# A change to a kernel

A Trainium2 kernel in raw Bass for eight cores. Each change is traced through the code before it is run; then its result is given, and at the end why.

## The reference

~~~python
import jax, jax.numpy as jnp
from jax import lax
import numpy as np
D_MODEL = 1024
BATCH = 8
SEQ = 2048
DEPTH = 2
DEC_BATCH = 128
DEC_SEQ = 1
PAST_LEN = 16384
PAGE_SIZE = 128
N_MIXERS = 2
N_POOL_LAYERS = (DEPTH + N_MIXERS - 1) // N_MIXERS
N_CONV_LAYERS = DEPTH // N_MIXERS
POOL_WINDOWS = (2, 4, 8, 16)
N_POOL_GROUPS = len(POOL_WINDOWS)
POOL_GROUP = D_MODEL // N_POOL_GROUPS
POOL_STATE = max(POOL_WINDOWS) - 1
CONV_WIDTH = 3
CONV_STATE = CONV_WIDTH - 1
D_CONV = D_MODEL
D_FF = 4 * D_MODEL
N_MEM = 256
MEM_HEADS = 4
MEM_HEAD_DIM = D_MODEL // MEM_HEADS
EPS = 1e-6
kernel_name = "hybrid_pool_shortconv_memxattn_step"
def rmsnorm(x, g):
    xf = x.astype(jnp.float32)
    y = xf * lax.rsqrt(jnp.mean(xf * xf, axis=-1, keepdims=True) + EPS)
    return (y * g.astype(jnp.float32)).astype(x.dtype)
def pool_mixer(u, prev, start_pos, w_pool, scale):
    b, t, d = u.shape
    ext = jnp.concatenate([prev, u], axis=1)
    c = jnp.cumsum(ext.astype(jnp.float32), axis=1)
    c = jnp.pad(c, ((0, 0), (1, 0), (0, 0)))
    end = c[:, POOL_STATE + 1:POOL_STATE + 1 + t]
    pos = start_pos + jnp.arange(t)
    means = []
    for g, w in enumerate(POOL_WINDOWS):
        sl = slice(g * POOL_GROUP, (g + 1) * POOL_GROUP)
        begin = c[:, POOL_STATE + 1 - w:POOL_STATE + 1 - w + t, sl]
        cnt = jnp.minimum(pos + 1, w).astype(jnp.float32)[None, :, None]
        means.append((end[..., sl] - begin) / cnt)
    pooled = jnp.concatenate(means, axis=-1) - u.astype(jnp.float32)
    pooled = pooled.reshape(b, t, N_POOL_GROUPS, POOL_GROUP).astype(u.dtype)
    y = jnp.einsum('btgc,gce->btge', pooled, w_pool).reshape(b, t, d)
    return y * scale, ext[:, -POOL_STATE:]
def conv_mixer(u, prev, w_in, w_conv, w_out):
    t = u.shape[1]
    bch = jnp.einsum('btd,de->bte', u, w_in)
    gate_b, gate_c, h = jnp.split(bch, 3, axis=-1)
    ext = jnp.concatenate([prev, gate_c * h], axis=1)
    conv = ext[:, 0:t] * w_conv[0]
    for k in range(1, CONV_WIDTH):
        conv = conv + ext[:, k:k + t] * w_conv[k]
    y = jnp.einsum('bte,ed->btd', gate_b * conv, w_out)
    return y, ext[:, -CONV_STATE:]
def mem_kv(mem, g_mem, w_kv):
    b, n, _ = mem.shape
    kv = jnp.einsum('bnd,de->bne', rmsnorm(mem, g_mem), w_kv)
    k, v = jnp.split(kv, 2, axis=-1)
    return (k.reshape(b, n, MEM_HEADS, MEM_HEAD_DIM), v.reshape(b, n, MEM_HEADS, MEM_HEAD_DIM))
def mem_attend(u, k, v, w_q, w_o):
    b, t, d = u.shape
    q = jnp.einsum('btd,de->bte', u, w_q).reshape(b, t, MEM_HEADS, MEM_HEAD_DIM)
    s = jnp.einsum('bthd,bnhd->bhtn', q, k).astype(jnp.float32) * (MEM_HEAD_DIM ** -0.5)
    p = jax.nn.softmax(s, axis=-1).astype(v.dtype)
    o = jnp.einsum('bhtn,bnhd->bthd', p, v).reshape(b, t, d)
    return jnp.einsum('btd,de->bte', o, w_o)
def sq_relu_mlp(u, w_up, w_down):
    h = jax.nn.relu(jnp.einsum('btd,df->btf', u, w_up))
    return jnp.einsum('btf,fd->btd', h * h, w_down)
def trunk(x, pool_prev, conv_prev, mem_k, mem_v, start_pos,
          g_mix, g_attn, g_ffn, g_final, w_pool, pool_scale,
          w_conv_in, w_conv, w_conv_out, w_q, w_o, w_up, w_down):
    new_pool, new_conv = [], []
    for i in range(DEPTH):
        j = i // N_MIXERS
        u = rmsnorm(x, g_mix[i])
        if i % N_MIXERS == 0:
            y, st = pool_mixer(u, pool_prev[j], start_pos, w_pool[j], pool_scale[j])
            new_pool.append(st)
        else:
            y, st = conv_mixer(u, conv_prev[j], w_conv_in[j], w_conv[j], w_conv_out[j])
            new_conv.append(st)
        x = x + y
        x = x + mem_attend(rmsnorm(x, g_attn[i]), mem_k[i], mem_v[i], w_q[i], w_o[i])
        x = x + sq_relu_mlp(rmsnorm(x, g_ffn[i]), w_up[i], w_down[i])
    return rmsnorm(x, g_final), jnp.stack(new_pool), jnp.stack(new_conv)
def setup_inputs(seed: int = 0) -> dict:
    key = jax.random.key(seed)
    ks = jax.random.split(key, 24)
    f32 = jnp.float32
    nrm = lambda k, shape, s: jax.random.normal(k, shape, f32) * s
    gain = lambda k, shape: 1.0 + 0.05 * jax.random.normal(k, shape, f32)
    mem_shape = (DEPTH, DEC_BATCH, N_MEM, MEM_HEADS, MEM_HEAD_DIM)
    return {
        "x_prompt": nrm(ks[0], (BATCH, SEQ, D_MODEL), 1.0),
        "x_sample": nrm(ks[1], (DEC_BATCH, DEC_SEQ, D_MODEL), 1.0),
        "state_pool": nrm(ks[2], (N_POOL_LAYERS, DEC_BATCH, POOL_STATE, D_MODEL), 1.0),
        "state_conv": nrm(ks[3], (N_CONV_LAYERS, DEC_BATCH, CONV_STATE, D_CONV), 1.0),
        "cache_mem_k": nrm(ks[4], mem_shape, 1.0),
        "cache_mem_v": nrm(ks[5], mem_shape, 1.0),
        "mem_prompt": nrm(ks[6], (BATCH, N_MEM, D_MODEL), 1.0),
        "g_mix": gain(ks[7], (DEPTH, D_MODEL)),
        "g_attn": gain(ks[8], (DEPTH, D_MODEL)),
        "g_mem": gain(ks[9], (DEPTH, D_MODEL)),
        "g_ffn": gain(ks[10], (DEPTH, D_MODEL)),
        "g_final": gain(ks[11], (D_MODEL,)),
        "w_pool": nrm(ks[12], (N_POOL_LAYERS, N_POOL_GROUPS, POOL_GROUP, POOL_GROUP), POOL_GROUP ** -0.5),
        "pool_scale": 0.5 + 0.1 * jax.random.normal(ks[13], (N_POOL_LAYERS, D_MODEL), f32),
        "w_conv_in": nrm(ks[14], (N_CONV_LAYERS, D_MODEL, 3 * D_CONV), D_MODEL ** -0.5),
        "w_conv": nrm(ks[15], (N_CONV_LAYERS, CONV_WIDTH, D_CONV), CONV_WIDTH ** -0.5),
        "w_conv_out": nrm(ks[16], (N_CONV_LAYERS, D_CONV, D_MODEL), D_CONV ** -0.5),
        "w_q": nrm(ks[17], (DEPTH, D_MODEL, D_MODEL), D_MODEL ** -0.5),
        "w_kv": nrm(ks[18], (DEPTH, D_MODEL, 2 * D_MODEL), D_MODEL ** -0.5),
        "w_o": nrm(ks[19], (DEPTH, D_MODEL, D_MODEL), D_MODEL ** -0.5),
        "w_up": nrm(ks[20], (DEPTH, D_MODEL, D_FF), D_MODEL ** -0.5),
        "w_down": nrm(ks[21], (DEPTH, D_FF, D_MODEL), D_FF ** -0.5),
    }
def reference(x_prompt, x_sample, state_pool, state_conv, cache_mem_k, cache_mem_v, mem_prompt,
              g_mix, g_attn, g_mem, g_ffn, g_final, w_pool, pool_scale,
              w_conv_in, w_conv, w_conv_out, w_q, w_kv, w_o, w_up, w_down):
    kvs = [mem_kv(mem_prompt, g_mem[i], w_kv[i]) for i in range(DEPTH)]
    mem_k_prompt = jnp.stack([kv[0] for kv in kvs])
    mem_v_prompt = jnp.stack([kv[1] for kv in kvs])
    b = x_prompt.shape[0]
    pool0 = jnp.zeros((N_POOL_LAYERS, b, POOL_STATE, D_MODEL), x_prompt.dtype)
    conv0 = jnp.zeros((N_CONV_LAYERS, b, CONV_STATE, D_CONV), x_prompt.dtype)
    y_prompt, new_pool_prompt, new_conv_prompt = trunk(
        x_prompt, pool0, conv0, mem_k_prompt, mem_v_prompt, 0,
        g_mix, g_attn, g_ffn, g_final, w_pool, pool_scale,
        w_conv_in, w_conv, w_conv_out, w_q, w_o, w_up, w_down)
    y_sample, new_pool_sample, new_conv_sample = trunk(
        x_sample, state_pool, state_conv, cache_mem_k, cache_mem_v, PAST_LEN,
        g_mix, g_attn, g_ffn, g_final, w_pool, pool_scale,
        w_conv_in, w_conv, w_conv_out, w_q, w_o, w_up, w_down)
    return (y_prompt, y_sample, new_pool_prompt, new_conv_prompt, mem_k_prompt, mem_v_prompt,
            new_pool_sample, new_conv_sample)
~~~

## The kernel

This version passes the check below. Parts that the changes do not touch are left out, as marked.

~~~python
import contextlib
from bisect import bisect_right
import numpy as np
import concourse.bass as bass
import concourse.mybir as mybir
from concourse.bass_utils import run_bass_kernel_spmd
F32 = mybir.dt.float32
BF16 = mybir.dt.bfloat16
AF = mybir.ActivationFunctionType
ALU = mybir.AluOpType
AX = mybir.AxisListType
PE, ACT, DVE, POOL, SP = "pe", "act", "dve", "pool", "sp"
# ... lines 13 to 22 left out
TILES = [(0, 416, 416, 0), (416, 416, 416, 0), (832, 416, 416, 0), (1248, 416, 416, 0), (1664, 400, 384, 16)]
NT = len(TILES)
TW = 416
# ... lines 26 to 28 left out
TAIL = 128
POOL_WINDOWS = (2, 4, 8, 16)
N_ATT_S = (7, 8)
class V:
    __slots__ = ("ap", "ivs", "excl")
    def __init__(self, ap, ivs, excl=False):
        self.ap, self.ivs, self.excl = ap, ivs, excl
# ... lines 36 to 45 left out
class Tracker:
# ... lines 47 to 56 left out
    def access(self, lo, hi, op, write, deps):
        i = self._split(lo)
        j = self._split(hi)
        for s in self.segs[i:j]:
            if s.w is not None and not (write and (s.rc or s.rd)):
# ... lines 62 to 71 left out
class Prog:
# ... lines 73 to 77 left out
    def add(self, eng, kind, fn, reads, writes, chan=None, after=()):
        op = Op()
        op.eng, op.kind, op.fn, op.chan = eng, kind, fn, chan
# ... lines 81 to 83 left out
        for v in reads:
            for lo, hi in v.ivs:
                self.tr.access(lo, hi, op, v.excl, deps)
        for v in writes:
            for lo, hi in v.ivs:
# ... lines 89 to 114 left out
def build_program():
# ... lines 116 to 152 left out
    PS = es.enter_context(nc.psum_tensor("PS", [128, 8, 512], F32))
    def DV(ap):
        return V(ap, [])
    class T:
        def __init__(self, off, dt, shape):
# ... lines 158 to 168 left out
            elif len(shape) == 3:
# ... lines 170 to 176 left out
        def __call__(self, *idx, p=None):
            idx = list(idx) + [slice(None)] * (len(self.shape) - len(idx))
            rng = []
            for i, d in zip(idx, self.shape):
                if isinstance(i, int):
                    rng.append((i, i + 1))
                else:
                    a = 0 if i.start is None else i.start
                    b = d if i.stop is None else i.stop
                    assert 0 <= a < b <= d, (idx, self.shape)
                    rng.append((a, b))
            key = (slice(None) if p is None else slice(p[0], p[1]),) + tuple(idx)
# ... lines 189 to 192 left out
            ivs = []
            def rec(dim, base):
                if dim == k - 1:
# ... lines 196 to 198 left out
                    ivs.append((self.off + lo * self.esz, self.off + hi * self.esz))
# ... lines 200 to 203 left out
            return V(ap, ivs)
    def sl(a, b):
        return slice(a, b)
    def PSv(bank, a, b, m=128):
        return V(PS[0:m, bank, a:b], [(PSB + bank * 2048, PSB + (bank + 1) * 2048)], excl=True)
    def PSr(bank, pat, m=128, **kw):
        return V(PS[0:m, bank, :].rearrange(pat, **kw), [(PSB + bank * 2048, PSB + (bank + 1) * 2048)], excl=True)
    def PSr2(bank):
        return V(PS[:, bank, 0:NCH * NS].rearrange("p (c b) -> p c b", c=NCH), PSv(bank, 0, 1).ivs, True)
    bank_ctr = [0]
    bank_mod = [7]
    def nxt():
        b = bank_ctr[0] % bank_mod[0]
        bank_ctr[0] += 1
        return b
    top = [0]
    def palloc(dt, shape):
        t = T(top[0], dt, shape)
# ... lines 222 to 225 left out
    U3 = [palloc(BF16, [NCH, TW]) for _ in range(NT)]
# ... lines 227 to 230 left out
    ONESB = palloc(BF16, [128])
# ... lines 232 to 236 left out
    OB = T(QS.off, BF16, [256])
# ... lines 238 to 243 left out
    class Scratch:
        def __init__(self, at=SCR0):
            self.top = at
        def alloc(self, dt, shape):
            t = T(self.top, dt, shape)
# ... lines 249 to 254 left out
    def mmx(out, lhsT, rhs, start, stop, is_transpose=False):
        P.add(PE, "c", lambda e, o=out.ap, l=lhsT.ap, r=rhs.ap: e.matmul(out=o, lhsT=l, rhs=r, start=start, stop=stop,
                                                                   is_transpose=is_transpose, skip_group_check=True),
              [lhsT, rhs], [out])
    def tp(out, in_, ident):
        P.add(PE, "c", lambda e, o=out.ap, i=in_.ap, d=ident.ap: e.transpose(out=o, in_=i, identity=d), [in_, ident], [out])
    def dot(out, in0, in1, acc):
        P.add(DVE, "c", lambda e, o=out.ap, a=in0.ap, b=in1.ap, c=acc.ap: e.scalar_tensor_tensor(
            out=o, in0=a, scalar=1.0, in1=b, op0=ALU.mult, op1=ALU.mult, accum_out=c), [in0, in1], [acc])
# ... lines 264 to 267 left out
    def act(out, in_, func, scale=1.0, bias=0.0):
        rd = [in_]
        sc = scale
        if isinstance(scale, V):
            rd.append(scale)
            sc = scale.ap
        P.add(ACT, "c", lambda e, o=out.ap, i=in_.ap: e.activation(out=o, in_=i, func=func, bias=bias, scale=sc), rd, [out])
    def stt(out, in0, scalar, in1, op0, op1, eng=DVE):
        rd = [in0, in1]
        sc = scalar
        if isinstance(scalar, V):
# ... lines 279 to 282 left out
    def tt(out, in0, in1, op, eng=DVE):
        P.add(eng, "c", lambda e, o=out.ap, a=in0.ap, b=in1.ap: e.tensor_tensor(out=o, in0=a, in1=b, op=op), [in0, in1], [out])
    def tsc(out, in0, s1, op0, eng=DVE):
        rd = [in0]
        sc = s1
        if isinstance(s1, V):
# ... lines 289 to 291 left out
    def cp(out, in_, eng=DVE):
        if eng == ACT:
            P.add(ACT, "c", lambda e, o=out.ap, i=in_.ap: e.copy(out=o, in_=i), [in_], [out])
        else:
            P.add(eng, "c", lambda e, o=out.ap, i=in_.ap: e.tensor_copy(out=o, in_=i), [in_], [out])
    def red(out, in_, eng=DVE):
        P.add(eng, "c", lambda e, o=out.ap, i=in_.ap: e.tensor_reduce(out=o, in_=i, axis=AX.X, op=ALU.add), [in_], [out])
    def memset(out, val, eng=DVE):
        P.add(eng, "c", lambda e, o=out.ap: e.memset(o, val), [], [out])
    def dma(q, out, in_, chan, after=()):
# ... lines 302 to 323 left out
    def claim(name, at=None):
        i = slot_free.pop(0) if at is None else at
        if at is not None:
# ... lines 327 to 332 left out
    USLOT = [T(U3OFF + i * NCH * D * 2, BF16, [NCH, D]) for i in range(2)]
# ... lines 334 to 336 left out
    def load(name, at=None):
# ... lines 338 to 340 left out
    def load_slowly(name):
        pieces.extend((name, kc) for kc in range(NCH))
# ... lines 343 to 351 left out
    memset(ONESB(), 1.0)
    memset(HALO(), 0.0)
    BUF = [T(SCRB + i * NCH * TW * 2, BF16, [NCH, TW]) for i in range(4)]
# ... lines 355 to 363 left out
    def norm_p(ti, U, RSTD, n=None):
        n = n or TILES[ti][1]
        bk = nxt()
        for i in range(2):
            for h in range(4):
                mmx(V(PS[32 * h:32 * h + 32, bk, 0:n], PSv(bk, 0, 1).ivs, True), ONESB(sl(0, 32)), U(4 * i + h, sl(0, n)), i == 0, i == 1)
        hi, lo = [T(RSTD.off + i * n * 2, BF16, [n]) for i in range(2)]
        cp(hi(), PSv(bk, 0, n), eng=ACT)
        tt(lo(), PSv(bk, 0, n), hi(), ALU.subtract)
    def norm_r(ti, U, RSTD, n=None):
        n = n or TILES[ti][1]
        bk = nxt()
        for i in range(2):
            mm(PSv(bk, 0, n), ONESB(), T(RSTD.off + i * n * 2, BF16, [n])(), i == 0, i == 1)
        act(PSv(bk, 0, n), PSv(bk, 0, n), AF.Ln, scale=1.0 / (32 * D), bias=EPS)
        act(RSTD(sl(0, n)), PSv(bk, 0, n), AF.Exp, scale=-0.5)
    def norm_s(ti, grow, U, RSTD, n=None, cs=range(NCH)):
        c0 = TILES[ti][0]
        n = n or TILES[ti][1]
        for c in cs:
            stt(U(c, sl(0, n)), X(c, sl(c0, c0 + n)), G(c, sl(grow, grow + 1)), RSTD(sl(0, n)), ALU.mult, ALU.mult)
# ... lines 385 to 387 left out
    def project(Wt, memn, dst, st, od, k, chan):
        bk = nxt()
# ... lines 390 to 393 left out
        cp(st(), PSv(bk, 0, 2 * NMEM), eng=ACT)
        cp(dst, V(st.ap.rearrange("p (j n) -> p j n", j=2), st().ivs), eng=DVE)
        dma(SP, DV(od[2 * k * 128:(2 * k + 2) * 128, :].rearrange("(j p) n -> p j n", p=128)),
            V(st.ap.rearrange("p (j n) -> p j n", j=2), st().ivs), chan)
    def prelude():
# ... lines 399 to 407 left out
        assert su.top <= U3OFF + U3_BYTES - TW * 4
        GV2 = T(ST[0].off, F32, [D])
        b1, b3 = Scratch(BUF[1].off), Scratch(BUF[3].off)
        XSR, UCB = b1.alloc(F32, [D]), b1.alloc(BF16, [D])
        UF = T(BUF[2].off, F32, [D])
        SCB = T(BUF[3].off, F32, [4, 256])
        STB = [b3.alloc(BF16, [D]) for _ in range(2)]
        UTM += [b3.alloc(BF16, [D]), T(BUF[2].off + UF.nbytes, BF16, [D])]
        PLS = b3.alloc(BF16, [NCH, NS])
        assert b3.top <= BUF[3].off + BUF[3].nbytes and b1.top <= BUF[1].off + BUF[1].nbytes
        STAT = T(SCRB + 4 * NCH * TW * 2, F32, [3, 20])
# ... lines 419 to 421 left out
        XB = XB[0:2] + [T(BUF[i].off, F32, [D]) for i in range(3)] + XB[2:4]
# ... lines 423 to 428 left out
        MEMN1 = T(GBC.off, BF16, [NCH, NMEM])
# ... lines 430 to 438 left out
        def rstd(i, p=None):
            act(st_(1, i, p), st_(0, i, p), AF.Ln, scale=1.0 / D, bias=EPS)
            act(st_(2, i, p), st_(1, i, p), AF.Exp, scale=-0.5)
        memset(STAT(), 1.0)
        act(st_(0, 19), st_(0, 18), AF.Exp)
# ... lines 444 to 456 left out
        cp(IDB(), IDF())
        def gains():
            bk = nxt()
            for c in range(NCH):
                tp(PSv(bk, c * 16, c * 16 + NGV), GV2(sl(c * 128, (c + 1) * 128), p=(0, NGV)), V(IDF.ap[0:NGV, 0:NGV], IDF().ivs))
            cp(G(sl(0, NCH), sl(0, NGV)), V(PS[:, bk, 0:128].rearrange("p (c r) -> p c r", c=NCH)[:, :, 0:NGV], PSv(bk, 0, 1).ivs, True))
        def poolw():
            for cc in range(2):
                for g in range(4):
                    stt(WP(cc, g), WPF[cc](g), G(2 * g + cc, sl(R_MIX, R_MIX + 1)), SCB(g), ALU.mult, ALU.mult)
        def weights():
            dma(POOL, SK(), DV(wsrc_sq(wsrc["wk0"])), f"w{slot_of['wk0']}", after=(P.last[ACT],))
        def poolws():
            for cc in range(2):
                tt(WPS(cc), WPF[cc](), SCB(), ALU.mult, eng=POOL)
# ... lines 472 to 474 left out
        def stA(tb):
# ... lines 476 to 478 left out
            tsc(u(), xrow(tb), st_(2, tb), ALU.mult)
        def last_rows():
            tb = 15
            pr = (96, 128)
            stt(UF(p=pr), XB[tb % NXB](p=pr), st_(2, tb, pr), GBC(p=pr), ALU.mult, ALU.mult)
            dma(SP, DV(npp_d), UF(p=(113, 128)), "uf")
        def stB(tb):
            bks = [nxt(), nxt()]
            utm, prev = UTM[tb % 4], UTM[(tb - 1) % 4]
            for c in range(NCH):
                wi = c // 2
                cs = sl(c * 128, (c + 1) * 128)
                bk, o = bks[c // 4], (c % 4) * 128
                b0 = wi * 160
                if tb == 0:
                    mmx(PSv(bk, o + 16, o + 128), utm(cs), BANDS(sl(b0 + 16, b0 + 128)), c % 4 == 0, True)
                    mmx(PSv(bk, o, o + 16), utm(cs), BANDS(sl(b0 + 144, b0 + 160)), False, True)
                else:
                    mmx(PSv(bk, o, o + 128), utm(cs), BANDS(sl(b0, b0 + 128)), c % 4 == 0, False)
                    mmx(PSv(bk, o, o + 16), prev(cs), BANDS(sl(b0 + 128, b0 + 144)), False, True)
            for half in range(2):
                cp(PLB[tb % 2](sl(half * 4, half * 4 + 4)), PSr(bks[half], "p (j t) -> p j t", j=4), eng=(ACT if half and tb % 2 else DVE))
        def stC(tb):
            bks = [nxt(), nxt()]
            pl = PLB[tb % 2]
            for half in range(2):
                for c in range(half * 4, half * 4 + 4):
                    mmx(PSv(bks[half], (c % 4) * 128, (c % 4 + 1) * 128), XB[tb % NXB](sl(c * 128, (c + 1) * 128)), IDF(),
                        c % 4 == 0, False, is_transpose=True)
                for g in range(half * 2, half * 2 + 2):
                    for j in range(2):
                        ec = 2 * g + j
                        out = PSv(bks[half], (ec % 4) * 128, (ec % 4 + 1) * 128)
                        for cc in range(2):
                            mmx(out, WP(cc, g, sl(j * 128, (j + 1) * 128)), pl(2 * g + cc), False, cc == 1)
                cp(X(sl(half * 4, half * 4 + 4), sl(tb * 128, (tb + 1) * 128)),
                   PSr(bks[half], "p (j t) -> p j t", j=4), eng=(ACT if half == 0 else DVE))
# ... lines 516 to 523 left out
        def mem_stats():
            for nb in range(2):
                sumsq(SQJ(), MR[nb](), st_(0, 16 + nb))
                rstd(16 + nb)
                tsc(MR[nb](), MR[nb](), st_(2, 16 + nb), ALU.mult)
        def mem_turn(half):
            bks = [nxt(), nxt()]
            for i in range(2):
                for j in range(2):
                    c = 4 * half + 2 * i + j
                    for nb in range(2):
                        tp(PSv(bks[i], j * 256 + nb * 128, j * 256 + (nb + 1) * 128), MR[nb](sl(c * 128, (c + 1) * 128)), IDF())
            for i in range(2):
                for j in range(2):
                    c = 4 * half + 2 * i + j
                    act(MEMN(c), PSv(bks[i], j * 256, (j + 1) * 256), AF.Copy, scale=G(c, sl(R_MEM, R_MEM + 1)))
                for j in range(2):
                    c = 4 * half + 2 * (1 - i) + j
                    tsc(MEMN1(c), PSv(bks[1 - i], j * 256, (j + 1) * 256), G(c, sl(R_MEM + 1, R_MEM + 2)), ALU.mult)
            if half == 1:
                spill.append(dma(SP, DV(memn_d), V(MEMN1.ap.rearrange("p c n -> p (c n)"), MEMN1().ivs), "spill"))
# ... lines 545 to 549 left out
        def wq_turn(dc):
            wt = WQT[dc % 2]
            for half in range(2):
                bk = nxt()
# ... lines 554 to 556 left out
                cp(wt(sl(half * 4, half * 4 + 4)), PSr(bk, "p (j t) -> p j t", j=4), eng=evac_eng())
        def foldk(dc):
            wt = WQT[dc % 2]
            for hp in range(2):
                bk = nxt()
# ... lines 562 to 565 left out
                cp(SQK(dc, sl(hp * 512, (hp + 1) * 512)), PSv(bk, 0, 512), eng=evac_eng())
        def foldv(h, nb):
            for half in range(2):
                bk = nxt()
# ... lines 570 to 572 left out
                cp(W("vwo0")(2 * h + nb, sl(half * 512, (half + 1) * 512)), PSv(bk, 0, 512), eng=evac_eng())
        P16 = (0, NS)
        def samples_a():
            bk = nxt()
            for c in range(NCH):
                tp(PSv(bk, c * 16, c * 16 + 16), XSR(sl(c * 128, (c + 1) * 128), p=P16), V(IDF.ap[0:NS, 0:NS], IDF().ivs))
            cp(X(sl(0, NCH), sl(SEQ, NTOK)), V(PS[:, bk, 0:128].rearrange("p (c r) -> p c r", c=NCH), PSv(bk, 0, 1).ivs, True))
            sumsq(UCB(p=P16), XSR(p=P16), st_(0, 18, P16))
            rstd(18, P16)
            stt(XSR(p=P16), XSR(p=P16), st_(2, 18, P16), GBC(p=P16), ALU.mult, ALU.mult)
            cp(UCB(p=P16), XSR(p=P16))
            dma(SP, DV(nps_d[:, 14, :]), XSR(p=P16), "ucf")
        def samples_b():
            bk = nxt()
# ... lines 587 to 593 left out
            cp(PLS(), V(PS[:, bk, 0:128].rearrange("p (c b) -> p c b", c=NCH), PSv(bk, 0, 1).ivs, True), eng=ACT)
        def samples_c():
            bk = nxt()
            for g in range(4):
                for j in range(2):
                    ec = 2 * g + j
                    for cc in range(2):
                        mm(PSv(bk, ec * 16, ec * 16 + 16), WPS(cc, g, sl(j * 128, (j + 1) * 128)), PLS(2 * g + cc), cc == 0, cc == 1)
            xv = X(sl(0, NCH), sl(SEQ, NTOK))
            tt(xv, V(PS[:, bk, 0:128].rearrange("p (c b) -> p c b", c=NCH), PSv(bk, 0, 1).ivs, True), xv, ALU.add)
# ... lines 604 to 641 left out
        late.extend(lambda k=k: kv("wv0", mv_d, k) for k in range(4))
        late.extend(lambda h=h, nb=nb: foldv(h, nb) for h in range(4) for nb in range(2))
    RSTDE = T(U3OFF + U3_BYTES - TW * 4, F32, [TW])
    RSTDQ = T(QS.off, F32, [TW])
# ... lines 646 to 648 left out
    def kv1_fill():
        TRK = T(BUF[1].off, BF16, [NCH, NMEM])
        TRV = [T(BUF[1].off + TRK.nbytes, BF16, [4, NMEM]), T(QS.off, BF16, [4, NMEM])]
# ... lines 652 to 654 left out
        def begin():
# ... lines 656 to 660 left out
            dma(SP, V(n.ap.rearrange("p c n -> p (c n)"), n().ivs), DV(memn_d), "memn", after=tuple(spill))
        def kv(name, od, dst, k):
            project(W(name), mem["n"], dst[k // 2](sl(k % 2 * 2, k % 2 * 2 + 2)), mem["st"][k % 2], od[1], k, f"kst{k % 2}")
        def foldk(dc):
            for hp in range(2):
                bk = nxt()
# ... lines 667 to 670 left out
                cp(W("wqk1")(dc, sl(hp * 512, (hp + 1) * 512)), PSv(bk, 0, 512), eng=evac_eng())
        def foldv(h, nb):
            for half in range(2):
                bk = nxt()
# ... lines 675 to 678 left out
                cp(W("vwo1")(2 * h + nb, sl(half * 512, (half + 1) * 512)), PSv(bk, 0, 512), eng=evac_eng())
# ... lines 680 to 685 left out
        trk = [T(TRK.off + hf * 4 * NMEM * 2, BF16, [4, NMEM]) for hf in range(2)]
# ... lines 687 to 694 left out
        def mid_k():
            free("kvx")
            claim("wqk1")
        items.append(mid_k)
# ... lines 699 to 714 left out
    def conv_begin():
        bank_mod[0] = 8
        s2 = Scratch(claim("convx").off)
        conv["gate"] = [s2.alloc(BF16, [NCH, TW]), BUF[2]]
        conv["ch"] = [s2.alloc(F32, [2 + TW]) for _ in range(2)]
# ... lines 720 to 724 left out
        conv["gc"] = [g.alloc(F32, [TW]) for _ in range(2)]
        conv["acc"] = [g.alloc(F32, [TW]) for _ in range(2)]
# ... lines 727 to 730 left out
    def conv_state2():
        STG, SCT = conv["stg"], conv["sct"]
        bk = nxt()
        for c in range(NCH):
            tp(PSv(bk, c * 32, (c + 1) * 32), STG(sl(c * 128, (c + 1) * 128), p=(0, 32)), V(IDF.ap[0:32, 0:32], IDF().ivs))
        cp(SCT(), V(PS[:, bk, 0:256].rearrange("p (c b j) -> p c b j", c=NCH, b=NS), PSv(bk, 0, 1).ivs, True))
    def conv_in(ti, mid):
        c0, n, npmt, ns = TILES[ti]
        last = ti == NT - 1
# ... lines 740 to 742 left out
        for c in range(NCH):
            k = c % 2
            bb, bc_, bh = nxt(), nxt(), nxt()
# ... lines 746 to 748 left out
            cp(GC[k](sl(0, n)), PSv(bc_, 0, n), eng=ACT)
            cp(CH[k](sl(0, 2)), HALO(c))
            tt(CH[k](sl(2, 2 + n)), PSv(bh, 0, n), GC[k](sl(0, n)), ALU.mult)
            act(ACC[k](sl(0, n)), CH[k](sl(2, 2 + n)), AF.Copy, scale=G(c, sl(R_WCONV + 2, R_WCONV + 3)))
            stt(ACC[k](sl(0, npmt)), CH[k](sl(1, 1 + npmt)), G(c, sl(R_WCONV + 1, R_WCONV + 2)), ACC[k](sl(0, npmt)),
                ALU.mult, ALU.add)
            stt(ACC[k](sl(0, npmt)), CH[k](sl(0, npmt)), G(c, sl(R_WCONV + 0, R_WCONV + 1)), ACC[k](sl(0, npmt)),
                ALU.mult, ALU.add)
            if last:
                for j in range(2):
                    stt(ACC[k](sl(npmt, n)), SCT(c, sl(0, NS), 1 - j), G(c, sl(R_WCONV + 1 - j, R_WCONV + 2 - j)),
                        ACC[k](sl(npmt, n)), ALU.mult, ALU.add)
                cp(conv["nc"](c), CH[k](sl(npmt, npmt + 2 + NS)))
            else:
                cp(HALO(c), CH[k](sl(npmt, npmt + 2)))
            tt(gate(c, sl(0, n)), PSv(bb, 0, n), ACC[k](sl(0, n)), ALU.mult)
            mid(c)
    def conv_out(ti):
        c0, n, npmt, ns = TILES[ti]
        Wco, gate = W("cout"), conv["gate"][ti % 2]
        for ec in range(NCH):
            bk = nxt()
            for kc in range(NCH):
                mm(PSv(bk, 0, n), Wco(kc, sl(ec * 128, (ec + 1) * 128)), gate(kc, sl(0, n)), kc == 0, kc == NCH - 1)
            tt(X(ec, sl(c0, c0 + n)), PSv(bk, 0, n), X(ec, sl(c0, c0 + n)), ALU.add)
    def conv_phase():
        conv_begin()
        for ti in range(NT):
            def mid(c, ti=ti):
                if c == 0 and ti:
                    conv_out(ti - 1)
                if ti == 0 and c == 2:
                    conv_state()
                if ti == 1 and c == 1:
                    conv_state2()
                if c == 1 and ti == NT - 1:
                    norm_a(SEQS[1][0], BUF[0], parts=2)
                if c == 2 and 0 < ti < NT - 1:
                    conv_nA(ti + 1)
                if c == (0 if ti == 0 else 2 if ti == NT - 1 else 3):
                    if ti == NT - 1:
                        norm_p(SEQS[1][0], BUF[0], RSTDQ)
                    else:
                        conv_nP(ti + 1)
                if c == (2 if ti == 0 else 3 if ti == NT - 1 else 5):
                    first_norm(1, RSTDQ) if ti == NT - 1 else conv_nB(ti + 1)
            conv_in(ti, mid)
        free("cin_b")
        load("wq1")
    def conv_tail():
        conv_out(NT - 1)
        free("cout")
        load_slowly("up1_0")
    def conv_tail2():
        STG, NCV = conv["stg"], conv["nc"]
        bks = [nxt(), nxt()]
        for c in range(NCH):
            tp(PSv(bks[c // 4], (c % 4) * 128, (c % 4 + 1) * 128, m=2 + NS), NCV(c), IDF())
        for hf in range(2):
            cp(STG(sl(hf * 512, (hf + 1) * 512), p=(0, 2 + NS)), PSv(bks[hf], 0, 512, m=2 + NS), eng=evac_eng())
        dma(SP, DV(ncp_d), STG(p=(0, 2)), "stg0")
        dma(SP, DV(ncs_d[:, 1, :]), STG(p=(2, 2 + NS)), "stg0")
        free("convx")
        load_slowly("dn1_0")
    def attn_phase(l, fill=()):
        bank_ctr[0] = bank_ctr[0] % 8 % 7
        bank_mod[0] = 7
        su = Scratch(U3OFF)
        KSU = [su.alloc(F32, [D]) for _ in range(4)]
# ... lines 818 to 823 stand in the diff
        qst = []
        QBU = [T(QS.off, BF16, [D]), T(U3OFF + 4 * 4096 + 2 * 4160 + 2 * TW * 4, BF16, [D])]
        assert QBU[1].off + QBU[1].nbytes <= RSTDE.off and su.top <= QBU[1].off
        QBA = [QBU[0], T(VWO.off + 2 * 4160, BF16, [D])]
        VSA = [T(VWO.off + i * 4160, BF16, [2, 4, 258]) for i in range(2)]
        WOS = T(WQK.off, BF16, [NCH, D])
        s2 = Scratch(SCRB)
        BT = [s2.alloc(BF16, [NCH, TW]) for _ in range(2)]
        PT = [s2.alloc(BF16, [NCH, TW]) for _ in range(2)]
        RSTDM = T(BT[0].off, F32, [TW])
        R = [T(BT[0].off + (i + 1) * TW * 4, F32, [TW]) for i in range(3)]
        H = [PT[1], PT[0]]
        HS = s2.alloc(BF16, [NCH, NS])
        seq = SEQS[l]
        n_last = TILES[NT - 1][1]
        n_att = N_ATT_S[l]
        OBK = 7
        def stage(b):
            return (KSU, VSU, "u") if b < n_att else (KSA, VSA, "a")
        def N2a(k):
            norm_a(seq[k], BT[k % 2])
        def N2p(k):
            norm_p(seq[k], BT[k % 2], RSTD)
        def N2b(k):
            norm_b(seq[k], R_ATTN + l, BT[k % 2], RSTD)
        def QSAMP():
            Wq = W(f"wq{l}")
            npmt = TILES[NT - 1][2]
            for hf in range(2):
                bk = nxt()
                for kc in range(NCH):
                    mm(PSv(bk, 0, 512, m=NS), BT[1](kc, sl(npmt, npmt + NS)), Wq(kc, sl(hf * 512, (hf + 1) * 512)), kc == 0, kc == NCH - 1)
                cp(QS(sl(hf * 512, (hf + 1) * 512), p=(0, NS)), PSv(bk, 0, 512, m=NS), eng=ACT)
            qst.append(dma(SP, DV(q_d[l]), QS(p=(0, NS)), "qst"))
# ... lines 858 to 864 stand in the diff
                bd = nxt()
                for x in range(2):
                    mm(PSv(bd, 0, n), ONESB(), pt(2 * h + x, sl(0, n)), x == 0, x == 1)
                act(PSv(bd, 0, n), PSv(bd, 0, n), AF.Ln)
# ... lines 869 to 883 stand in the diff
            for ec in range(NCH):
                bk = nxt()
                for m in range(NCH):
                    mm(PSv(bk, 0, n), VWO(m, sl(ec * 128, (ec + 1) * 128)), pt(m, sl(0, n)), m == 0, m == NCH - 1)
                tt(X(ec, sl(c0, c0 + n)), PSv(bk, 0, n), X(ec, sl(c0, c0 + n)), ALU.add)
                mid(ec)
        def SDK(b):
            KS, _, nm = stage(b)
            for x in range(2):
                i = (2 * b + x) % 4
                dma(SP, KS[i](), DV(ck_d[l, b, x * 128:(x + 1) * 128, :]), f"k{nm}{i}")
        def SDQ(b):
            dma(SP, (QBU if b < n_att else QBA)[b % 2](), DV(q_d[l, b:b + 1, :].broadcast_to([128, D])), f"qb{b % 2}", after=tuple(qst))
        def SDV(b):
            _, VS, nm = stage(b)
            v = VS[b % 2]
            for x in range(2):
                memset(v(x, sl(0, 4), sl(256, 257)), 1.0, eng=POOL)
                dma(POOL, v(x, sl(0, 4), sl(0, 256)), DV(cv_d[l, b, x * 128:(x + 1) * 128, :].rearrange("p (h e) -> p h e", h=4)), f"v{nm}{b % 2}")
        def SA(b):
            KS, _, _ = stage(b)
            qb = (QBU if b < n_att else QBA)[b % 2]
            for x in range(2):
                for h in range(4):
                    kv = KS[(2 * b + x) % 4](sl(h * 256, (h + 1) * 256))
                    dot(kv, kv, qb(sl(h * 256, (h + 1) * 256)), SS(b % 4, sl(x * 4 + h, x * 4 + h + 1)))
            memset(PBZ[b % 2](), 0.0, eng=POOL)
        def SE(b):
            act(PBZ[b % 2](sl(0, 8), b), SS(b % 4), AF.Exp, scale=1.0 / 16.0)
        def SB(b):
            _, VS, _ = stage(b)
            for x in range(2):
                for h in range(4):
                    mmx(V(PS[32 * h:32 * h + NS, OBK, 0:257], PSv(OBK, 0, 1).ivs, True), PBZ[b % 2](x * 4 + h),
                        VS[b % 2](x, h, sl(0, 257)), b == 0 and x == 0, b == NS - 1 and x == 1)
        def sample(b):
            last = n_att - 1 if b < n_att else NS - 1
            if b not in (0, n_att):
                SB(b - 1)
            if b < last:
                SDK(b + 1)
                SDV(b + 1)
                SDQ(b + 1)
            SA(b)
        def fin_a():
            for h in range(4):
                p = (32 * h, 32 * h + NS)
                pv = lambda a, b_: V(PS[p[0]:p[1], OBK, a:b_], PSv(OBK, 0, 1).ivs, True)
                recip(RDS(p=p), pv(256, 257))
                tsc(OB(p=p), pv(0, 256), RDS(p=p), ALU.mult)
        def fin_b():
            for h in range(4):
                p = (32 * h, 32 * h + NS)
                bk = nxt()
                for j in range(2):
                    mm(PSv(bk, j * NS, (j + 1) * NS), OB(sl(j * 128, (j + 1) * 128), p=p),
                       V(IDB.ap[p[0]:p[1], p[0]:p[1]], IDB().ivs), True, True)
                cp(OTS(sl(2 * h, 2 * h + 2)), V(PS[:, bk, 0:2 * NS].rearrange("p (j b) -> p j b", j=2), PSv(bk, 0, 1).ivs, True),
                   eng=evac_eng())
        XSM = X(sl(0, NCH), sl(SEQ, NTOK))
        def small(Wt, rhs):
            bk = nxt()
            for ec in range(NCH):
                for kc in range(NCH):
                    mm(PSv(bk, ec * NS, (ec + 1) * NS), Wt(kc, sl(ec * 128, (ec + 1) * 128)), rhs(kc), kc == 0, kc == NCH - 1)
            return bk
        def fin_c():
            tt(XSM, PSr2(small(WOS, OTS)), XSM, ALU.add)
            act(HS(), XSM, AF.Square)
        U4 = U3[NT - 1]
        npm = TILES[NT - 1][2]
        def fin_n():
            bk = nxt()
            for c in range(NCH):
                mm(PSv(bk, 0, NS), ONESB(), HS(c), c == 0, c == NCH - 1)
            act(PSv(bk, 0, NS), PSv(bk, 0, NS), AF.Ln, scale=1.0 / D, bias=EPS)
            act(RSTDM(sl(0, NS)), PSv(bk, 0, NS), AF.Exp, scale=-0.5)
            for c in range(NCH):
                stt(U4(c, sl(npm, npm + NS)), X(c, sl(SEQ, NTOK)), G(c, sl(R_FFN + l, R_FFN + l + 1)), RSTDM(sl(0, NS)), ALU.mult, ALU.mult)
        def mini_a():
            bk = small(W(f"up{l}_0"), lambda kc: U4(kc, sl(npm, npm + NS)))
            r = R[0](sl(0, NCH * NS))
            act(r, PSv(bk, 0, NCH * NS), AF.Relu)
            tt(HS(), V(R[0].ap[:, 0:NCH * NS].rearrange("p (c b) -> p c b", c=NCH), r.ivs),
               V(R[0].ap[:, 0:NCH * NS].rearrange("p (c b) -> p c b", c=NCH), r.ivs), ALU.mult)
        def mini_b():
            tt(XSM, PSr2(small(W(f"dn{l}_0"), HS)), XSM, ALU.add)
        rc = [0]
        def N3a(ti):
            norm_a(ti, BT[1] if ti == 0 else U3[ti], TILES[ti][2])
        def N3p(ti):
            norm_p(ti, BT[1] if ti == 0 else U3[ti], RSTDM if ti > 1 else RSTD, TILES[ti][2])
        def N3b(ti):
            norm_b(ti, R_FFN + l, BT[1] if ti == 0 else U3[ti], RSTDM if ti > 1 else RSTD, TILES[ti][2])
        def stA(q, ti, j, mid=None):
            c0, n, npmt, ns = TILES[ti]
            n = npmt if q == 0 else n
            Wu = W(f"up{l}_{q}")
            h = H[j % 2]
            u = BT[1] if q == 0 and ti == 0 else U3[ti]
            for fc in range(NCH):
                bk = nxt()
                for kc in range(NCH):
                    mm(PSv(bk, 0, n), Wu(kc, sl(fc * 128, (fc + 1) * 128)), u(kc, sl(0, n)), kc == 0, kc == NCH - 1)
                r = R[rc[0] % 3]
                rc[0] += 1
                act(r(sl(0, n)), PSv(bk, 0, n), AF.Relu)
                if q == 0:
                    act(h(fc, sl(0, n)), r(sl(0, n)), AF.Square)
                else:
                    tt(h(fc, sl(0, n)), r(sl(0, n)), r(sl(0, n)), ALU.mult)
                if mid is not None:
                    mid(fc)
        def stB(q, ti, j, mid=None, cols=None):
            c0, n, npmt, ns = TILES[ti]
            n = npmt if q == 0 else n
            a0, a1 = cols or (0, n)
            Wd = W(f"dn{l}_{q}")
            h = H[j % 2]
            for ec in range(NCH):
                bk = nxt()
                for fc in range(NCH):
                    mm(PSv(bk, 0, a1 - a0), Wd(fc, sl(ec * 128, (ec + 1) * 128)), h(fc, sl(a0, a1)), fc == 0, fc == NCH - 1)
                tt(X(ec, sl(c0 + a0, c0 + a1)), PSv(bk, 0, a1 - a0), X(ec, sl(c0 + a0, c0 + a1)), ALU.add)
                if summed[0] is not None:
                    summed[0](ec)
                if mid is not None:
                    mid(ec)
        if l == 1:
            SDK(0)
            SDV(0)
        def pre_of(b, first):
            return (lambda: SE(b - 1)) if b > first else None
        todo = [(pre_of(b, 0), lambda b=b: sample(b)) for b in range(n_att)]
        todo.append((pre_of(n_att, 0), lambda: SB(n_att - 1)))
        def step():
            if todo:
                todo.pop(0)[1]()
# ... lines 1022 to 1027 stand in the diff
                    trickle()
                if l == 0 and (k == 1 or k == 0 and m > 3):
                    late.pop(0)()
                if k == 0:
                    if l == 1 and m == 1:
                        conv_tail()
                    if m == 1:
                        N2a(1)
                    if m == 3:
                        N2p(1)
                    if m == 5:
                        N2b(1)
                    if l == 1 and m == 6:
                        conv_tail2()
                    return
                if k == 1 and m == 0:
                    N2p(2)
                if k == 1 and m == 2:
                    N2b(2)
                if l == 0 and k == 1:
                    return
                if m == 3:
                    pre()
                if m == 5:
# ... lines 1052 to 1062 stand in the diff
                SDK(0)
                SDV(0)
            if k + 2 < NT:
                N2a(k + 2)
# ... lines 1067 to 1075 stand in the diff
                        pre()
                    if ec == 3:
                        step()
                    if k < NT - 1:
                        if ec == 4:
                            N2p(k + 2) if k + 2 < NT else N3p(0)
                        if ec == 7:
                            N2b(k + 2) if k + 2 < NT else N3b(0)
                O(k - 1, mid_k)
        SDK(n_att)
        def mid_o(ec):
            if ec == 0:
                N3a(1)
            if ec % 2 == 0:
                trickle()
            if ec == 1:
                pre()
            if ec == 3:
                step()
            if ec == 4:
                N3p(1)
            if ec == 6:
                N3b(1)
        O(NT - 1, mid_o)
        assert not todo and not pieces
        SDV(n_att)
        SDQ(n_att)
        yield
        todo = [(pre_of(b, n_att), lambda b=b: sample(b)) for b in range(n_att, NS)]
        def last_k():
            SB(NS - 1)
            free(f"vwo{l}")
            load(f"dn{l}_1")
            dma(POOL, WOS(), DV(wsrc_sq(wo_d[l])), "wos")
            if l == 0:
                dma(SP, DV(nps_d[:, 0:14, :]), DV(spool_d.rearrange("(b j) d -> b j d", j=15)[:, 1:15, :]), "d2d")
        def settle():
            mini_b()
            free(f"wqk{l}", f"up{l}_0", f"dn{l}_0")
            load(f"up{l}_2")
        todo.append((pre_of(NS, n_att), last_k))
        todo += [(None, f) for f in (fin_a, fin_b, fin_c, fin_n, mini_a, settle)]
        items = [(q, ti) for q in range(4) for ti in range(NT)]
        def mid_m(c):
            if c == 1:
                pre()
            if c == 3:
                step()
            if (c in (1, 4, 6) or pace or l == 1 and c == 3 and len(fill) > 2) and not todo and fill:
                f = fill[0]
                if not (hasattr(f, "need") and not slot_free):
                    fill.pop(0)
                    if f is not None:
                        f()
        stA(0, 0, 0, mid_m)
        cp(U3[0](), BT[1]())
        for j, (q, ti) in enumerate(items):
            if q == 0 and ti + 2 < NT:
                N3a(ti + 2)
            if j + 1 < len(items):
                q1, t1 = items[j + 1]
                stA(q1, t1, j + 1, mid_m)
                if t1 == NT - 1 and q1:
                    free(f"up{l}_{q1}")
                    if q1 < 3:
                        load(f"dn{l}_{q1 + 1}")
            nrm = q == 0 and ti + 2 < NT
# ... lines 1143 to 1145 left out
            if l == 1 and j == len(items) - 1:
                stB(q, ti, j, mid_m, (TAIL, n_last))
                yield ("T", j)
# ... lines 1149 to 1151 left out
            if ti == NT - 1 and q:
# ... lines 1153 to 1157 left out
    def finish_phase():
        OUT, RST = [], []
        for i in range(2):
            o = claim(f"final{i}").off
            OUT.append(T(o, F32, [NCH, TW]))
            RST.append(T(o + OUT[i].nbytes, F32, [TW]))
# ... lines 1164 to 1172 left out
        def block(a, b, SQ):
# ... lines 1174 to 1176 left out
            RS = RST[k]
            out = OUT[k] if n == TW else T(OUT[k].off, F32, [NCH, n])
# ... lines 1179 to 1181 left out
            def scale(cs):
                for c in cs:
                    stt(out(c), X(c, sl(a, b)), G(c, sl(R_FINAL, R_FINAL + 1)), RS(sl(0, n)), ALU.mult, ALU.mult)
# ... lines 1185 to 1188 left out
            return sq, lambda: norm_p(0, SQ, RS, n), lambda: norm_r(0, SQ, RS, n), scale, RS
        def tile(ti):
            sq, p, r, scale, _ = block(TILES[ti][0], TILES[ti][0] + TILES[ti][1], U3[ti])
            return sq, [p, None, r] + [lambda c=c: scale((c, c + 1)) for c in range(0, NCH, 2)]
        def rest():
            t0, n = TILES[NT - 1][0], TILES[NT - 1][1]
            sq, p, r, scale, _ = block(t0 + TAIL, t0 + n, T(U3[NT - 1].off, BF16, [NCH, n - TAIL]))
            return sq, [p, None, None, r], lambda: scale(range(NCH))
        def last():
            t0 = TILES[NT - 1][0]
            SQ = T(U3[NT - 1].off + NCH * (TILES[NT - 1][1] - TAIL) * 2, BF16, [NCH, TAIL])
            sq, _, _, scale, RS = block(t0, t0 + TAIL, SQ)
            def stat():
                bk = nxt()
                for c in range(NCH):
                    mm(PSv(bk, 0, TAIL), ONESB(), SQ(c), c == 0, c == NCH - 1)
                act(PSv(bk, 0, TAIL), PSv(bk, 0, TAIL), AF.Ln, scale=1.0 / D, bias=EPS)
                act(RS(sl(0, TAIL)), PSv(bk, 0, TAIL), AF.Exp, scale=-0.5)
            return sq, stat, lambda: scale(range(NCH))
        return tile, rest, last
    prelude()
    for at in attn_phase(0, kv1_fill()):
# ... lines 1211 to 1224 left out
    for at in attn_phase(1, fill):
        if at == (2, NT - 1):
            f_tile, f_rest, f_last = finish_phase()
        elif at and at[0] == "A" and at[1] >= 3 * NT:
            if at[1] < 4 * NT - 1:
                summed[0], its = f_tile(at[1] - 3 * NT)
# ... lines 1231 to 1233 left out
        elif at and at[0] == "T":
            fill.extend(its)
            summed[0], l_stat, l_scale = f_last()
        elif at and at[0] == 3 and at[1] < NT - 1:
            fill.extend(its)
# ... lines 1239 to 1250 left out
    def emit(name, e):
        known = {}
        for op in P.q[name]:
# ... lines 1254 to 1266 left out
            elif op.sig:
# ... lines 1268 to 1354 left out
~~~

## The check

Each version is built for the chip and then run in the instruction-level simulator with its race detector on. The run must end, and the outputs must be finite and agree with the reference within bounds. A version can fail by a data race, a semaphore race, a deadlock, NaN or inf, wrong values, a read of memory that it has not written, or a refusal by the build. The simulator fills memory that was never written with NaN and refuses most reads of bytes that still belong to an earlier tile. The race detector takes semaphore waits and drains, with what follows from them, as order. Queue order serves between TensorE's matmuls and transposes, except in the row-tile case below; on another engine it does not order a compute instruction's write after an earlier compute instruction's read, whatever the distance. It also counts as data races, when nothing orders them, two engines on one PSUM bank and 32-partition quadrant, reads included; two matmuls from different row tiles of one tiling mode into one bank and quadrant; and two Pool instructions in which different Q7 cores both read or both write the same 16 partitions, the cores being counted from each operand's start partition. A wait on an engine's compute instruction covers its earlier compute instructions. Most reads of SBUF or PSUM bytes last written under another tensor's name are refused, padding included.

## Change 1, to the kernel above

~~~diff
--- before.py
+++ after.py
@@ -818,6 +818,7 @@
         VSU = [su.alloc(BF16, [2, 4, 258]) for _ in range(2)]
         RD = [su.alloc(F32, [TW]) for _ in range(2)]
         RSTD = T(RSTDE.off, F32, [TW])
+        RDP = [T(RD[1].off + i * TW * 2, BF16, [TW]) for i in range(2)]
         assert su.top <= RSTD.off
         WQK, VWO = W(f"wqk{l}"), W(f"vwo{l}")
         KSA = [T(WQK.off + i * 4096, F32, [D]) for i in range(4)]
@@ -858,7 +859,7 @@
             SDQ(0)
             free(f"wq{l}")
             load_slowly(f"up{l}_1" if l else "up0_0")
-        def S(k, mid):
+        def S(k, mid, before):
             n = TILES[seq[k]][2]
             ut, pt = BT[k % 2], PT[k % 2]
             def den(h):
@@ -869,15 +870,44 @@
                 act(RD[h % 2](sl(0, n)), PSv(bd, 0, n), AF.Exp, scale=-1.0)
                 for x in range(2):
                     tt(pt(2 * h + x, sl(0, n)), pt(2 * h + x, sl(0, n)), RD[h % 2](sl(0, n)), ALU.mult)
+            def den_sums():
+                bd = nxt()
+                for x in range(2):
+                    for h in range(4):
+                        mmx(V(PS[32 * h:32 * h + 32, bd, 0:n], PSv(bd, 0, 1).ivs, True), ONESB(sl(0, 32)), pt(2 * h + x, sl(0, n)), x == 0, x == 1)
+                act(PSv(bd, 0, n), PSv(bd, 0, n), AF.Ln, scale=32.0)
+                act(PSv(bd, 0, n), PSv(bd, 0, n), AF.Exp, scale=-1.0)
+                cp(RDP[0](sl(0, n)), PSv(bd, 0, n), eng=ACT)
+                tt(RDP[1](sl(0, n)), PSv(bd, 0, n), RDP[0](sl(0, n)), ALU.subtract)
+            spread = []
+            def den_spread():
+                bks = [nxt() for _ in range(4)]
+                for i in range(2):
+                    for h in range(4):
+                        p = (32 * h, 32 * h + 32)
+                        mmx(PSv(bks[h], 0, n), V(ONESB.ap[p[0]:p[1]], ONESB().ivs), RDP[i](sl(0, n), p=p), i == 0, i == 1)
+                spread.extend(bks)
+            def den_mul(h):
+                for x in range(2):
+                    tt(pt(2 * h + x, sl(0, n)), PSv(spread[h], 0, n), pt(2 * h + x, sl(0, n)), ALU.mult)
+            whole = k == NT - 1
             for m in range(NCH):
                 bk = nxt()
                 for kc in range(NCH):
                     mm(PSv(bk, 0, n), WQK(kc, sl(m * 128, (m + 1) * 128)), ut(kc, sl(0, n)), kc == 0, kc == NCH - 1)
                 act(pt(m, sl(0, n)), PSv(bk, 0, n), AF.Exp, scale=1.0 / 16.0)
-                if m % 2 == 1 and m > 1:
+                if whole and m % 2 == 1 and m > 1:
                     den(m // 2 - 1)
+                if before is not None:
+                    if m == 0:
+                        before[1]()
+                    if l == 0 and k == 1:
+                        for h in range(4 if m == 0 else 0):
+                            before[2](h)
+                    elif m < 4:
+                        before[2](m)
                 mid(m)
-            return lambda: den(3)
+            return (lambda: den(3), None, None) if whole else (den_sums, den_spread, den_mul)
         def O(k, mid):
             c0, _, n, _ = TILES[seq[k]]
             pt = PT[k % 2]
@@ -1022,6 +1052,7 @@
         def pre():
             if todo and todo[0][0] is not None:
                 todo[0][0]()
+        dens = None
         for k in range(NT):
             def mid_s(m, k=k):
                 if m % 2 and k:
@@ -1052,11 +1083,11 @@
                     step()
             if k == 1:
                 QSAMP()
-                den3()
+                dens[0]()
                 if l == 0:
                     free("wv0")
                     load_slowly("dn0_0")
-            den3 = S(k, mid_s)
+            dens = S(k, mid_s, dens)
             if l == 0 and k == 1:
                 free("wo0")
                 load_slowly("up0_1")
@@ -1067,9 +1098,9 @@
             elif k + 2 == NT:
                 N3a(0)
             if k > 0:
-                def mid_k(ec, k=k, den3=den3):
-                    if ec == 0:
-                        den3()
+                def mid_k(ec, k=k, dens=dens):
+                    if ec == (0 if k == NT - 1 else 5):
+                        dens[0]()
                     if ec % 2 == 0:
                         trickle()
                     if ec == 1:
~~~

### Trace

1. The diff, hunk by hunk.
- Hunk 1 adds `RDP`: two BF16 rows of TW placed over `RD[1]`.
- Hunk 2 gives `S` a third argument, `before`.
- Hunk 3 adds `den_sums` (one bank, four column tiles), `den_spread` (four banks, four row tiles) and `den_mul` (DVE, PSUM times `pt`). The old `den` stays only for `k == NT - 1`. It calls `before[1]` and `before[2]` inside the m loop and returns a triple.
- Hunk 4 sets `dens = None`.
- Hunk 5 replaces `den3()` with `dens[0]()` at k == 1 and passes `dens` into `S`.
- Hunk 6 calls `dens[0]()` at ec 5, or at ec 0 for the last k.

2. Space for `RDP`. `RDP[i]` starts at `RD[1].off + i * TW * 2`, so the rows cover 0..831 and 832..1663 of `RD[1]`, which is 416 * 4 = 1664 bytes. `QBU[1]` begins at 4*4096 + 2*4160 + 2*1664 = 28032 past U3OFF, the end of `RD[1]` if each VSU takes 4160. Nothing grows. The names resemble `norm_p`/`norm_r`, where rows made by separate T objects at one address are written and read. The body of T is left out; here, moreover, the same `RDP` objects write and read.

3. Is `RD[1]` overwritten between `den_sums` and `den_spread`? `den` runs only when `whole`. In S(4) it runs at m = 3 (h = 0, RD[0]), m = 5 (h = 1, RD[1]) and m = 7 (h = 2, RD[0]). `before[1]()` of tile 3 was recorded at m = 0. The ACT write of RD[1] therefore comes after the PE reads, and `tr.access` sees the same byte intervals. That overlap is ordered.

4. Arithmetic. For each h, `ONESB(sl(0, 32))` is K = 128, M = 32, and the output is partitions 32h..32h+31. Every one of those rows holds the sum of pt(2h) and pt(2h+1) over 128 memories each, which is the denominator D_h. Ln with scale 32 gives ln(32 D_h), and Exp with scale -1 gives 1/(32 D_h). `RDP[0]` is its bf16 part and `RDP[1]` the remainder. `den_spread` adds 32 rows of each, 32/(32 D_h) = 1/D_h, onto 128 partitions. `den_mul(h)` multiplies pt(2h) and pt(2h+1) by it. The hi/lo pair keeps about 16 bits before pt rounds to bf16 anyway. The values hold.

5. Accumulation flags. In `den_sums`, x is the outer loop and start is x == 0 for each h. The Trainium skill's PSUM page has `first_mm` clear only the written quadrants of the bank, so h = 1 does not clear h = 0. All 128 partitions are written before the Ln reads them. In `den_spread` each h has its own bank with start at i = 0 and accumulation at i = 1. Nothing is lost between groups.

6. Row tiles. Could two row tiles meet in one bank and quadrant? `bks = [nxt() for _ in range(4)]` with `bank_mod[0] = 7` gives four distinct banks, and none is OBK = 7. Bank bks[h] gets only row tile h from these eight matmuls. i = 0 and i = 1 on it are of the same row tile, where queue order counts. The earlier user of each bank was evacuated by ACT or DVE, and PE has to wait for that reader before writing; the reader waited for its matmul. A later user likewise waits on `den_mul`. Row starts 0, 32, 64 and 96 match operand starts: `ONESB.ap[p[0]:p[1]]` and `RDP[i](..., p=p)` both begin at 32h, output at 0. This closes through bank separation and the evacuations.

7. Can the rotation hand out bks[h] again before `den_mul(h)` is recorded? Let bks be b..b+3. The fourth later `nxt()` returns bks[0], the fifth bks[1], the sixth bks[2] and the seventh bks[3]. Allowed allocations before mul(0), mul(1), mul(2), mul(3) are 3, 4, 5, 6.
- l = 0, k = 1: `late.pop(0)()` would take two banks per m, but `range(4 if m == 0 else 0)` issues all four muls at m = 0 before `mid(0)`. Count 0.
- l = 1, k = 1: mul(0) at 0. mid(0) runs N2p(2), 1. m = 1 takes a bank, 2, mul(1). m = 2, 3, mul(2). mid(2) runs N2b(2), 4 through `norm_r`. m = 3, 5, mul(3). Five is below seven.
- k = 2 and 3: no allocation in `mid_s`; 1, 2, 3 before mul(1), mul(2), mul(3).
- k = 4: m = 3 takes its bank, then `den(0)` takes one, 4, before mul(3).
`pre` and `step` reach SE, SA and SB, which use OBK alone. The body of `trickle` is left out; `pieces` hold weight pieces to load. The printed counts all fit.

8. Is every pt normalised exactly once before O reads it?
- Tile 0: S(0) has before None; `dens[0]()` runs at k == 1, S(1) spreads and multiplies, then O(0).
- Tile 1: `mid_k` of k = 1 captured S(1)'s triple and runs the sums at ec 5 of O(0). S(2) multiplies; O(1) follows.
- Tile 3: sums in O(2), muls in S(4), then O(3).
- Tile 4: den(0..2) in S(4), den(3) at ec 0 of O(3), then O(4). The None entries of this triple are never called, since the k loop ends.
In S(k+1), ACT writes PT[(k+1)%2] while the muls touch PT[k%2], so the parities differ.

9. Widths. `n` is bound in the closure of its own S, so a 384-wide tile is summed, spread and multiplied over 384 columns. A following 416-wide S does not change it, and no unwritten column of `RDP` is read.

10. Engines and operands. `tt(RDP[1], PSv, RDP[0])` and `den_mul` have one PSUM input each on DVE, with bf16 outputs in SBUF. In-place ACT writes to PSUM are fp32. In `den_sums`, ACT `cp` and DVE `tt` both read bank bd; `excl=True` passes reads as writes to the tracker, and `tt` also needs `RDP[0]`. That pair is serialised.

11. Added neighbours. PE in S(k+1): after group m = 0 come eight spread matmuls, whose `RDP` came from ACT and DVE ops recorded earlier. DVE `den_mul` overwrites pt after the PE sums read it, and it waits on the spread matmuls, which are later in the PE queue. Could moving the sums form a cycle? Each wait points to an op recorded before it, so no cycle arises. The removed early `den` calls leave no reader of `RD` behind outside `whole`.

12. Weighing. No fault turned up in the printed lines. The riskiest access is `den_mul(3)` reading bks[3] after other banks have rotated; it is closed by the count of 5 against 7 at l = 1, k = 1, and for l = 0 by `for h in range(4 if m == 0 else 0)`. Next is the four-row-tile spread, closed by four separate banks. The forecast is a pass, with a small remainder for omitted helpers.

Verdict before the run: it passes the check (chance of passing: 89 in 100).

### Result

The version passed the check. It also gave the right result on a Trainium2 chip.

## Why change 1 passed

A near version gave wrong values:

~~~text
output 0 (8, 2048, 1024): relative error 6.350e-01 (under 2e-2 is asked for); farthest at (2, 13, 666): 3.795445203781128 for -3.493171453475952
output 1 (128, 1, 1024): relative error 4.493e-03 (under 2e-2 is asked for); farthest at (16, 0, 746): 0.1054583266377449 for 0.08407951891422272
output 2 (1, 8, 15, 1024): relative error 2.274e-07 (under 2e-2 is asked for); farthest at (0, 5, 11, 816): 3.8622078895568848 for 3.8622117042541504
output 3 (1, 8, 2, 1024): relative error 5.373e-03 (under 2e-2 is asked for); farthest at (0, 7, 1, 715): -4.854157447814941 for -4.896419048309326
[cut]
~~~

From that version to this one:

~~~diff
--- before.py
+++ after.py
@@ -902,5 +902,8 @@
                     if m == 0:
                         before[1]()
-                    if m < 4:
+                    if l == 0 and k == 1:
+                        for h in range(4 if m == 0 else 0):
+                            before[2](h)
+                    elif m < 4:
                         before[2](m)
                 mid(m)
~~~

The weak place is how long the four banks from `bks = [nxt() for _ in range(4)]` must survive. With `bank_mod[0] = 7`, the fourth to seventh later `nxt()` calls return bks[0] to bks[3], so mul(0..3) tolerate 3, 4, 5 and 6 calls.

At l = 0, k = 1 each `mid(m)` also runs `late.pop(0)()`. The printed `late.extend` lines give four `kv` items, matching the four pops at k = 0, then eight `foldv` items of two banks each. With one multiply per m, mul(1) would come after 4 calls, mul(2) after 7 and mul(3) after 11. Heads 2 and 3 would then be scaled by other matmul results. `for h in range(4 if m == 0 else 0)` puts all four multiplies at count 0.

The near version lacks that branch. Its message shows output 0 off by 6.350e-01 with the farthest element at position 13, likely in the first tile. Output 1, whose samples take their own path, stays at 4.493e-03. The tracker follows recorded order, so a reused bank is synchronised and gives wrong values, not a race. The rule comes from the code.

The trace in hindsight. The forecast was right. Step 7 decided it: it gave the limits 3, 4, 5, 6, named `late.pop(0)()` as the danger and closed it with the branch that the near version lacks. Recounted, l = 1, k = 1 gives 0, 2, 3 and 5 calls, within the limits. Step 7 rests on the left-out bodies of `trickle` and of `norm_b` (taken to call `norm_r` once), and step 2 on the left-out body of T. The passing run and the right result on the chip settle the doubts about the row tiles and the `RDP` overlay for this version.

To carry over. When a change holds rotating PSUM banks across callbacks, count every `nxt()` call between taking a bank and its last read, for each layer and trip, and compare with the rotation length; a dependency tracker orders the reuse but does not keep the old data.
